# Stick-breaking branch: the later-key sum for the first key tile is formed on Pool and ACT and fed to the PE as one split operand, with changes to buffer overlays and waits

A Trainium2 kernel in raw Bass, reviewed for correctness before it was run.

## The reference

~~~python
import math
import jax, jax.numpy as jnp
from jax import lax
import numpy as np
D_MODEL = 1024
BATCH = 1
SEQ = 512
DEPTH = 2
DEC_BATCH = 1
DEC_SEQ = 64
PAST_LEN = 256
CHUNK = 64
QBLK = 128
HEAD_DIM = 64
N_HEADS = D_MODEL // 128
BRANCH_W = N_HEADS * HEAD_DIM
N_BRANCH = 3
N_IDX = 4
IDX_DIM = 64
TOPK_MAX = 256
ROT_DIM = HEAD_DIM // 4
ROPE_THETA = 500000.0
D_FF = ((8 * D_MODEL // 3 + 255) // 256) * 256
CONV_W = 3
FORGET_BIAS = 2.0
EPS = 1e-6
NEG = -1e30
IN_SIZES = (BRANCH_W, HEAD_DIM, HEAD_DIM, N_IDX * IDX_DIM, IDX_DIM, N_IDX,
            BRANCH_W, BRANCH_W, BRANCH_W,
            BRANCH_W, BRANCH_W, BRANCH_W, N_HEADS)
IN_W = sum(IN_SIZES)
kernel_name = 'hybrid_stream_encoder_dsa_stickbreak_fox_step'
def rmsnorm(x, g):
    xf = x.astype(jnp.float32)
    y = xf * lax.rsqrt(jnp.mean(xf * xf, axis=-1, keepdims=True) + EPS)
    return (y * g.astype(jnp.float32)).astype(x.dtype)
def rope(x, pos):
    half = ROT_DIM // 2
    freq = ROPE_THETA ** (-jnp.arange(half, dtype=jnp.float32) / half)
    ang = pos.astype(jnp.float32)[:, None] * freq[None, :]
    shape = (1, pos.shape[0]) + (1,) * (x.ndim - 3) + (half,)
    cos = jnp.cos(ang).reshape(shape)
    sin = jnp.sin(ang).reshape(shape)
    xr = x[..., :ROT_DIM].astype(jnp.float32)
    x1, x2 = xr[..., :half], xr[..., half:]
    rot = jnp.concatenate([x1 * cos - x2 * sin, x2 * cos + x1 * sin], axis=-1).astype(x.dtype)
    return jnp.concatenate([rot, x[..., ROT_DIM:]], axis=-1)
def sweep_queries(fn, q_pos, *q_arrays):
    T = q_pos.shape[0]
    if T <= QBLK:
        return fn(q_pos, *q_arrays)
    nb = T // QBLK
    def split(a):
        return jnp.moveaxis(a.reshape((a.shape[0], nb, QBLK) + a.shape[2:]), 1, 0)
    out = lax.map(lambda args: fn(*args), (q_pos.reshape(nb, QBLK),) + tuple(split(a) for a in q_arrays))
    out = jnp.moveaxis(out, 0, 1)
    return out.reshape((out.shape[0], T) + out.shape[3:])
def dsa_block(q_pos, q, qi, wi, k, v, ki, k_pos, topk):
    f32 = jnp.float32
    dots = jnp.einsum('bqhd,bkd->bqhk', qi.astype(f32), ki.astype(f32)) * IDX_DIM ** -0.5
    score = jnp.einsum('bqhk,bqh->bqk', jax.nn.relu(dots), wi.astype(f32))
    adm = (k_pos[None, :] // CHUNK) <= (q_pos[:, None] // CHUNK)
    score = jnp.where(adm[None], score, NEG)
    top_val, top_idx = lax.top_k(score, topk)
    valid = top_val > 0.5 * NEG
    gather = jax.vmap(lambda rows, idx: rows[idx])
    kg = gather(k, top_idx).astype(f32)
    vg = gather(v, top_idx).astype(f32)
    s = jnp.einsum('bqhd,bqkd->bhqk', q.astype(f32), kg) * HEAD_DIM ** -0.5
    s = jnp.where(valid[:, None], s, NEG)
    p = jax.nn.softmax(s, axis=-1)
    return jnp.einsum('bhqk,bqkd->bqhd', p, vg).astype(q.dtype)
def sb_block(q_pos, q, k, v, k_pos):
    f32 = jnp.float32
    z = jnp.einsum('bqhd,bkhd->bhqk', q.astype(f32), k.astype(f32)) * HEAD_DIM ** -0.5
    strict = k_pos[None, :] < q_pos[:, None]
    la = jnp.where(strict, jax.nn.log_sigmoid(-z), 0.0)
    after = lax.cumsum(la, axis=3, reverse=True) - la
    a = jnp.where(strict, jnp.exp(jax.nn.log_sigmoid(z) + after), 0.0)
    return jnp.einsum('bhqk,bkhd->bqhd', a, v.astype(f32)).astype(q.dtype)
def fox_block(q_pos, q, fq, k, v, fk, k_pos):
    f32 = jnp.float32
    s = jnp.einsum('bqhd,bkhd->bhqk', q.astype(f32), k.astype(f32)) * HEAD_DIM ** -0.5
    s = s + jnp.moveaxis(fq, 1, 2)[:, :, :, None] - jnp.moveaxis(fk, 1, 2)[:, :, None, :]
    causal = k_pos[None, :] <= q_pos[:, None]
    p = jax.nn.softmax(jnp.where(causal, s, NEG), axis=-1)
    return jnp.einsum('bhqk,bkhd->bqhd', p, v.astype(f32)).astype(q.dtype)
def token_mix(xn, past, w_in, b_f, w_branch, w_gate, w_out):
    B, T, _ = xn.shape
    L = T if past is None else past[0].shape[1] + T
    pos = jnp.arange(L - T, L)
    points = np.cumsum(IN_SIZES)[:-1].tolist()
    (a_q, a_k, a_v, i_q, i_k, i_w, b_q, b_k, b_v, c_q, c_k, c_v, c_f) = jnp.split(xn @ w_in, points, axis=-1)
    heads = lambda t: t.reshape(B, T, N_HEADS, HEAD_DIM)
    a_q = rope(heads(a_q), pos)
    a_k = rope(a_k, pos)
    i_q = rope(i_q.reshape(B, T, N_IDX, IDX_DIM), pos)
    i_k = rope(i_k, pos)
    i_w = i_w * N_IDX ** -0.5
    b_q, b_k, b_v = heads(b_q), heads(b_k), heads(b_v)
    c_q, c_k, c_v = heads(c_q), heads(c_k), heads(c_v)
    c_logf = jax.nn.log_sigmoid(c_f.astype(jnp.float32) + b_f.astype(jnp.float32))
    new_rows = (a_k, a_v, i_k, b_k, b_v, c_k, c_v, c_logf)
    if past is None:
        ka, va, kia, kb, vb, kc, vc, logf = new_rows
    else:
        ka, va, kia, kb, vb, kc, vc, logf = (jnp.concatenate([p_, n_], axis=1) for p_, n_ in zip(past, new_rows))
    k_pos = jnp.arange(L)
    topk = max(1, min(TOPK_MAX, L // 4))
    fk = jnp.cumsum(logf.astype(jnp.float32), axis=1)
    fq = fk[:, L - T:]
    o_a = sweep_queries(lambda qp, q, qi, wi: dsa_block(qp, q, qi, wi, ka, va, kia, k_pos, topk), pos, a_q, i_q, i_w)
    o_b = sweep_queries(lambda qp, q: sb_block(qp, q, kb, vb, k_pos), pos, b_q)
    o_c = sweep_queries(lambda qp, q, f: fox_block(qp, q, f, kc, vc, fk, k_pos), pos, c_q, fq)
    o = jnp.stack([o_a, o_b, o_c], axis=2).reshape(B, T, N_BRANCH, BRANCH_W)
    branch = jnp.einsum('btnw,nwd->btnd', o, w_branch)
    gate = jax.nn.sigmoid((xn @ w_gate).reshape(B, T, N_BRANCH, D_MODEL))
    return jnp.einsum('btnd,btnd->btd', gate, branch) @ w_out, new_rows
def conv_ffn(xn, conv_past, w_up, conv_w, conv_b, w_down):
    T = xn.shape[1]
    h = xn @ w_up
    hp = jnp.concatenate([conv_past.astype(h.dtype), h], axis=1)
    hc = conv_b + conv_w[0] * hp[:, 0:T]
    for i in range(1, CONV_W):
        hc = hc + conv_w[i] * hp[:, i:i + T]
    g, u = jnp.split(hc, 2, axis=-1)
    return (jax.nn.silu(g) * u) @ w_down, hp[:, -(CONV_W - 1):]
def trunk(x, past, norm_mix, w_in, b_f, w_branch, w_gate, w_out, norm_ffn, w_up, conv_w, conv_b, w_down, norm_final):
    per_layer = []
    for l in range(DEPTH):
        lp = None if past is None else tuple(c[l] for c in past[:-1])
        m, rows = token_mix(rmsnorm(x, norm_mix[l]), lp, w_in[l], b_f[l], w_branch[l], w_gate[l], w_out[l])
        x = x + m
        if past is None:
            conv_past = jnp.zeros((x.shape[0], CONV_W - 1, 2 * D_FF), x.dtype)
        else:
            conv_past = past[-1][l]
        f, conv_state = conv_ffn(rmsnorm(x, norm_ffn[l]), conv_past, w_up[l], conv_w[l], conv_b[l], w_down[l])
        x = x + f
        per_layer.append(rows + (conv_state,))
    new_state = tuple(jnp.stack(s, axis=0) for s in zip(*per_layer))
    return rmsnorm(x, norm_final), new_state
def setup_inputs(seed: int = 0) -> dict:
    key = jax.random.key(seed)
    ks = jax.random.split(key, 24)
    f32 = jnp.float32
    nrm = lambda k, shape, scale=1.0: scale * jax.random.normal(k, shape, f32)
    F2 = 2 * D_FF
    return {
        'x_prompt': nrm(ks[0], (BATCH, SEQ, D_MODEL)),
        'x_sample': nrm(ks[1], (DEC_BATCH, DEC_SEQ, D_MODEL)),
        'cache_a_k': nrm(ks[2], (DEPTH, DEC_BATCH, PAST_LEN, HEAD_DIM)),
        'cache_a_v': nrm(ks[3], (DEPTH, DEC_BATCH, PAST_LEN, HEAD_DIM)),
        'cache_a_idx_k': nrm(ks[4], (DEPTH, DEC_BATCH, PAST_LEN, IDX_DIM)),
        'cache_b_k': nrm(ks[5], (DEPTH, DEC_BATCH, PAST_LEN, N_HEADS, HEAD_DIM)),
        'cache_b_v': nrm(ks[6], (DEPTH, DEC_BATCH, PAST_LEN, N_HEADS, HEAD_DIM)),
        'cache_c_k': nrm(ks[7], (DEPTH, DEC_BATCH, PAST_LEN, N_HEADS, HEAD_DIM)),
        'cache_c_v': nrm(ks[8], (DEPTH, DEC_BATCH, PAST_LEN, N_HEADS, HEAD_DIM)),
        'cache_c_logf': jax.nn.log_sigmoid(FORGET_BIAS + nrm(ks[9], (DEPTH, DEC_BATCH, PAST_LEN, N_HEADS))),
        'state_ffn_conv': nrm(ks[10], (DEPTH, DEC_BATCH, CONV_W - 1, F2)),
        'norm_mix': 1.0 + nrm(ks[11], (DEPTH, D_MODEL), 0.02),
        'w_in': nrm(ks[12], (DEPTH, D_MODEL, IN_W), D_MODEL ** -0.5),
        'b_f': FORGET_BIAS + nrm(ks[13], (DEPTH, N_HEADS), 0.5),
        'w_branch': nrm(ks[14], (DEPTH, N_BRANCH, BRANCH_W, D_MODEL), BRANCH_W ** -0.5),
        'w_gate': nrm(ks[15], (DEPTH, D_MODEL, N_BRANCH * D_MODEL), D_MODEL ** -0.5),
        'w_out': nrm(ks[16], (DEPTH, D_MODEL, D_MODEL), D_MODEL ** -0.5),
        'norm_ffn': 1.0 + nrm(ks[17], (DEPTH, D_MODEL), 0.02),
        'w_up': nrm(ks[18], (DEPTH, D_MODEL, F2), D_MODEL ** -0.5),
        'conv_w': nrm(ks[19], (DEPTH, CONV_W, F2), CONV_W ** -0.5),
        'conv_b': nrm(ks[20], (DEPTH, F2), 0.02),
        'w_down': nrm(ks[21], (DEPTH, D_FF, D_MODEL), D_FF ** -0.5),
        'norm_final': 1.0 + nrm(ks[22], (D_MODEL,), 0.02),
    }
def reference(x_prompt, x_sample, cache_a_k, cache_a_v, cache_a_idx_k, cache_b_k, cache_b_v, cache_c_k, cache_c_v,
              cache_c_logf, state_ffn_conv, norm_mix, w_in, b_f, w_branch, w_gate, w_out, norm_ffn, w_up, conv_w,
              conv_b, w_down, norm_final):
    weights = (norm_mix, w_in, b_f, w_branch, w_gate, w_out, norm_ffn, w_up, conv_w, conv_b, w_down, norm_final)
    y_prompt, (p_a_k, p_a_v, p_a_idx_k, p_b_k, p_b_v, p_c_k, p_c_v, p_c_logf, p_ffn_conv) = trunk(x_prompt, None, *weights)
    past = (cache_a_k, cache_a_v, cache_a_idx_k, cache_b_k, cache_b_v, cache_c_k, cache_c_v, cache_c_logf, state_ffn_conv)
    y_sample, (s_a_k, s_a_v, s_a_idx_k, s_b_k, s_b_v, s_c_k, s_c_v, s_c_logf, s_ffn_conv) = trunk(x_sample, past, *weights)
    return (y_prompt, y_sample, p_a_k, p_a_v, p_a_idx_k, p_b_k, p_b_v, p_c_k, p_c_v, p_c_logf, p_ffn_conv,
            s_a_k, s_a_v, s_a_idx_k, s_b_k, s_b_v, s_c_k, s_c_v, s_c_logf, s_ffn_conv)
_drawn_inputs = setup_inputs
def setup_inputs(seed=0):
    import zlib
    import numpy as np
    out = dict(_drawn_inputs(seed))
    spreads = {}
    factors = {}
    for name, (base, spread) in spreads.items():
        noise = np.random.default_rng([zlib.crc32(name.encode()), seed]).standard_normal(out[name].shape)
        drawn = base * np.exp(spread * noise) if base else spread * noise
        out[name] = __import__('jax').numpy.asarray(drawn.astype(out[name].dtype))
    for name, factor in factors.items():
        out[name] = (out[name] * factor).astype(out[name].dtype)
    return out
~~~

## The kernel before

This version passed the check below.

Parts that the change does not touch are left out, as marked.

~~~python
from contextlib import ExitStack
import concourse.bass as bass
from concourse import mybir
F32 = mybir.dt.float32
F32R = mybir.dt.float32r
BF16 = mybir.dt.bfloat16
ALU = mybir.AluOpType
ACT = mybir.ActivationFunctionType
AX_X = mybir.AxisListType.X
P = 128
D_MODEL = 1024
KD = D_MODEL // P
LAYERS = 2
TP = 512
TS = 64
T = TP + TS
HALF = T // 2
PAST = 256
KEYS = T + PAST
HD = 64
HEADS = 8
IDX_HEADS = 4
D_FF = 2816
FT = D_FF // P
FH = FT // 2
CONV = 3
EPS = 1e-6
NEG = -1e30
TAKEN = -3e38
TOPK_P = 128
TOPK_S = 80
ROT = 16
SMALL = HD + IDX_HEADS + HEADS
QT = TP // P
U_KI, U_IQ, U_SMALL = 0, 1, 3
B, C, A = 0, 1, 2
U_Q = {B: 4, C: 28, A: 52}
U_V = {B: 8, C: 32}
U_K = {B: 12, C: 36}
U_G = {B: 16, C: 40, A: 56}
U_BR = {B: 24, C: 48, A: 64}
U_OUT = 68
U_UP = 76
U_DOWN = U_UP + 2 * FH
U_HALF = 2 * FH + 12
UNITS = U_UP + 2 * U_HALF
CHUNKS = 2 * UNITS
SPLIT_SLOTS = 4
RAW_SLOTS = 2
D_KI, D_IQ0, D_PASSED, D_SMALL = range(4)
D_Q = {B: 4, C: 37, A: 70}
D_V = {B: 8, C: 41}
D_K = {B: 9, C: 42}
D_G = {B: 13, C: 46, A: 74}
D_BR = {B: 29, C: 62, A: 90}
D_OUT = 98
D_UP = 106
D_DOWN = D_UP + 2 * FH
D_HALF = 2 * FH + KD
D_USES = D_UP + 2 * D_HALF
assert UNITS % RAW_SLOTS == 0 and CHUNKS % SPLIT_SLOTS == 0 and D_USES % 2 == 0 and D_UP % 2 == 0
C_ID, C_NTRI, C_NONE, C_ONE, C_ROT, C_COS, C_SIN, C_END = 0, 128, 256, 384, 512, 640, 640 + T, 640 + 2 * T
M_ID, M_SB, M_SBN, M_CA, M_CAN, M_SEL, M_END = 0, 128, 256, 320, 448, 576, 576 + HEADS * P
R_GM = 0
R_GF = R_GM + LAYERS * KD
R_GE = R_GF + LAYERS * KD
R_BF = R_GE + KD
R_CW = R_BF + LAYERS
R_CB = R_CW + LAYERS * 2 * FT * CONV
R_SS = R_CB + LAYERS * 2 * FT
R_END = R_SS + LAYERS * 2 * FT * 2
PAIRS = HEADS // 2
ROWS = (slice(0, HD), slice(HD, P))
ROOT_ROW, TURNED = 96, 97
YZX = ((0, 1024), (1024, 1920), (1920, 2944))
SP_Z, SP_S, SP_X = 1024, (1280, 1408, 1792), 1920
STAGE = ((0, 1024), (1024, 2048), (2048, 2560), (2560, 2944))
I_SEG = ((0, 512, 640), (1024, 384, 256), (1792, 256, 0))
I_SAMPLES = 2304
I_QT = (3, 2, 1)
I_ADDS = (2, 4, 6, 7)
DVE_STRIDE, ACT_STRIDE, POOL_STRIDE = 1024, 512, 128
TURNED_UNITS = (U_KI, U_IQ, U_IQ + 1) + tuple(U_Q[A] + j for j in range(4))
OTHER_HALF = U_HALF - UNITS
def encoder(nc, xT, w, const, masks, par, ki_past, v_past, bc_k_past, bc_v_past, lf_past,
            y, o_ki, o_k, o_v, o_av, o_lf, o_conv):
    with ExitStack() as ctx:
        def sb(name, shape, dt=F32):
            return ctx.enter_context(nc.sbuf_tensor(name, shape, dt))
        def shared(*groups):
            made, size = [], 0
            for group in groups:
                with ExitStack() as stage:
                    made += [stage.enter_context(nc.sbuf_tensor(n, s, d)) for n, s, d in group]
# ... lines 95 to 100 left out
                size = max(size, words)
            sb(groups[0][0][0] + "_space", [P, size])
            return made
        x = sb("x", [P, KD, T])
        xh = sb("xh", [P, KD, T], F32R)
        xl = sb("xl", [P, KD, T], F32R)
        q, k, v, g, _, oh, _, ol, ah, al = shared(
            [("q", [P, 4, T], F32), ("k", [P, 4, KEYS], F32), ("v", [P, 7, HEADS * HD], F32),
             ("g", [P, KD, T], F32)],
            [("over_q", [P, 4 * T], F32), ("oh", [P, 4, T], F32R), ("rest_of_k", [P, 4 * PAST], F32),
             ("ol", [P, 4, T], F32R)],
            [("ah", [P, FH, T], F32R), ("al", [P, FH, T], F32R)])
        k2, _, chosen = shared(
            [("k2", [P, 2, KEYS], F32)],
            [("over_k2", [P, KEYS], F32), ("chosen", [P, 1664], BF16)])
        av = sb("av", [P, 7, HD])
        z, hi, lo, sample_q = shared(
            [("z", [P, KD, T], F32)],
            [("hi", [P, 1920], F32R), ("lo", [P, 1920], F32R), ("sample_q", [P, PAIRS, 2 * TS], F32)])
        w1, w2, _, iq, sq, sumsq, hb, cv, at, _, hx, _, xp = shared(
            [("w1", [P, 2944], F32), ("w2", [P, 2944], F32)],
            [("over_w1", [P, 2944], F32), ("iq", [P, 2, T], F32), ("sq", [P, T], F32), ("sumsq", [P, T], F32)],
            [("hb", [P, 2, T + 4], F32), ("cv", [P, 2, T + 2], F32), ("at", [P, T], F32)],
            [("before_hx", [P, 2944 + 1920], F32), ("hx", [P, 1024], F32R)],
            [("before_xp", [P, 2944 + 2 * T], F32), ("xp", [P, KD, 2 * TS], F32R)])
        scores = sb("scores", [P, 1152])
        scores_s = sb("scores_s", [P, PAST + TS])
        top8 = sb("top8", [P, 4, 8])
        raw = [sb(f"raw{i}", [P, 1024]) for i in range(RAW_SLOTS)]
        wh = sb("wh", [P, SPLIT_SLOTS, 512], F32R)
        wl = sb("wl", [P, SPLIT_SLOTS, 512], F32R)
        tmp = sb("tmp", [P, T])
        rstd = sb("rstd", [P, T])
        rt = sb("rt", [P, 6])
# ... lines 135 to 154 left out
        dbank = [ctx.enter_context(nc.psum_tensor(f"d{i}", [P, 1024], F32)) for i in range(2)]
        ab = ctx.enter_context(nc.psum_tensor("ab", [P, 4, 512], F32))
# ... lines 157 to 163 left out
        def sem(name):
            return ctx.enter_context(nc.semaphore(name))
# ... lines 166 to 173 left out
            "shifted", "norms", "acc_ready", "lns", "rstd_ready", "iq1_taken", "xh_ready"))
        xl_ready = [sem("xl_even"), sem("xl_odd")]
        first_squares, last_square, last_sum = sem("first_squares"), sem("last_square"), sem("last_sum")
        first_half, last_x, samples_paired = sem("first_half"), sem("last_x"), sem("samples_paired")
        roped = sem("roped")
        past_i, past_b, past_c = sem("past_i"), sem("past_b"), sem("past_c")
        v_taken, v_ready, small_turned, small_taken = sem("v_taken"), sem("v_ready"), sem("small_turned"), sem("small_taken")
        logf_mm, ly_ready, lt_ready, logf_ready, fparts_ready = map(sem, (
            "logf_mm", "ly_ready", "lt_ready", "logf_ready", "fparts_ready"))
        dots, relus, idx_added, chosen_ready = map(sem, ("dots", "relus", "idx_added", "chosen_ready"))
        zs, soft, sp_his, sp_los, sp_los_pool, late, sufs, atts = map(sem, (
            "zs", "soft", "sp_his", "sp_los", "sp_los_pool", "late", "sufs", "atts"))
        sample_apart, sp_hxs = sem("sample_apart"), sem("sp_hxs")
        ss, maxes, exps, scaled, turned, pts = map(sem, ("ss", "maxes", "exps", "scaled", "turned", "pts"))
        pvs, o_ready, oh_ready, ol_ready, gates_ready = map(sem, ("pvs", "o_ready", "oh_ready", "ol_ready", "gates_ready"))
        z_ready, gate_lns, gate_subs = sem("z_ready"), sem("gate_lns"), sem("gate_subs")
        hb_ready, taps, conv_done, silu_done, act_ready, ah_ready, al_ready = map(sem, (
            "hb_ready", "taps", "conv_done", "silu_done", "act_ready", "ah_ready", "al_ready"))
        st_ki, st_k, st_v, st_small, st_lf, st_conv, st_y = map(sem, (
            "st_ki", "st_k", "st_v", "st_small", "st_lf", "st_conv", "st_y"))
        layer_stored = sem("layer_stored")
        conv_rows, y_ready = sem("conv_rows"), sem("y_ready")
        dve_steps, act_steps, pool_steps = sem("dve_steps"), sem("act_steps"), sem("pool_steps")
        START = 1
        FROM_ONE = (dfree[0], dfree[1], conv_done, act_ready, al_ready)
# ... lines 199 to 230 left out
        @block.sync
        def _(sp):
            sp.dma_start(pr[:], par).then_inc(s_par, 16)
            sp.dma_start(x[:, 0, :], xT[:, 0, :]).then_inc(s_x[0], 16)
            sp.dma_start(raw[0][:], w[0]).then_inc(landed[0], 16)
            for j in range(1, KD):
                sp.dma_start(x[:, j, :], xT[:, j, :]).then_inc(s_x[j], 16)
            sp.dma_start(raw[1][:], w[1]).then_inc(landed[1], 16)
            sp.dma_start(cf[:, 0:C_COS], const[:, 0:C_COS]).then_inc(s_const, 16)
            for u in range(2, LAYERS * UNITS):
                sp.wait_ge(low_done, 2 * u - 2)
                sp.dma_start(raw[u % 2][:], w[u]).then_inc(landed[u % 2], 16)
                if u == 2:
                    for a, rows in in_rows(const[:, C_COS:C_END]):
                        sp.dma_start(cf[a:a + 8, C_COS:C_END], rows).then_inc(s_angles, 16)
                    sp.dma_start(w1[:, 0:M_END], masks).then_inc(s_masks, 16)
                if u % UNITS == 3:
                    l = u // UNITS
                    if l:
                        sp.wait_ge(idx_added, l * 8)
                    for a, rows in in_rows(ki_past[l:l + 1].rearrange("a p t n -> (a p) t n")):
                        sp.dma_start(k2[a:a + 8, :, T:KEYS], rows).then_inc(past_k2, 16)
                if u % UNITS == 9:
                    l = u // UNITS
                    sp.wait_ge(roped, l * 8 + 1)
                    for a, rows in in_rows(o_ki[l:l + 1].rearrange("a p n -> (a p) n")):
                        sp.dma_start(rows, ki[a:a + 8]).then_inc(st_ki, 16)
            for half in range(2):
                for j in range(KD):
                    sp.wait_ge(y_ready, KD * half + j + 1)
                    a = HALF * half
                    sp.dma_start(y[:, j, a:a + HALF], z[:, j, a:a + HALF]).then_inc(st_y, 16)
            sp.wait_ge(st_y, 32 * KD)
            sp.wait_ge(st_ki, 256 * LAYERS)
        @block.gpsimd
        def _(pool):
            n = [0]
            def square(j):
                if j == 0:
                    pool.tensor_tensor(sumsq[:], x[:, 0, :], x[:, 0, :], ALU.mult).then_inc(pool_steps, 1)
                    n[0] += 1
                    return
                if j > 1:
                    pool.wait_ge(pool_steps, n[0])
                pool.tensor_tensor(sq[:], x[:, j, :], x[:, j, :], ALU.mult).then_inc(pool_steps, 1)
                n[0] += 1
                pool.wait_ge(pool_steps, n[0])
                pool.tensor_tensor(sumsq[:], sumsq[:], sq[:], ALU.add).then_inc(pool_steps, 1)
                n[0] += 1
            def low_z(l, kk):
                pool.wait_ge(xh_ready, (l * 3 + 1) * KD + kk + 1)
                pool.tensor_tensor(xl[:, kk, :], z[:, kk, :], xh[:, kk, :].bitcast(F32), ALU.subtract).then_inc(xl_ready[1], 1)
            for l in range(LAYERS):
                pool.wait_ge(small_taken, l + 1)
# ... lines 285 to 288 left out
                for m in (B, C):
                    for j in (2, 3):
                        wait_taken(pool, l, D_K[m] + j)
                    pool.dma_start(o_k[2 * l + m:2 * l + m + 1].rearrange("a p t n -> (a p) t n"), k[:, :, 0:T]).then_inc(st_k, 16)
                    pool.wait_ge(v_ready, l * 2 + m + 1)
                    apart(pool)
                    ov = o_v[2 * l + m:2 * l + m + 1]
                    pool.dma_start(ov[:, 0:TP, :].rearrange("a (t p) n -> (a p) t n", p=P), v[:, 0:4, :]).then_inc(st_v, 16)
                    pool.dma_start(ov[:, TP:T, :].rearrange("a p n -> (a p) n"), v[0:TS, 4, :]).then_inc(st_v, 16)
                    if m == B:
                        for p in range(PAIRS):
                            pool.wait_ge(sp_his, l * PAIRS + p + 1)
                            pool.tensor_tensor(lo[:, 0:1024], w1[:, 0:1024], hi[:, 0:1024].bitcast(F32),
                                               ALU.subtract).then_inc(sp_los_pool, 1)
                for kk in range(1, KD, 2):
                    low_z(l, kk)
                for j in range(KD - 1):
                    wait_taken(pool, l, D_OUT + j)
                    square(j)
                pool.wait_ge(pool_steps, n[0])
                pool.sem_inc(acc_ready, 1)
                for f in range(2):
                    with pool.Fori(0, FH) as i:
                        pool.wait_ge(ah_ready, l * FT + f * FH + i + 1)
                        pool.tensor_tensor(al[:, bass.ds(i, 1), :].rearrange("p a n -> p (a n)"), at[:],
                                           ah[:, bass.ds(i, 1), :].rearrange("p a n -> p (a n)").bitcast(F32),
                                           ALU.subtract).then_inc(al_ready, 1)
                for j in range(KD - (l == LAYERS - 1)):
                    d = D_DOWN + j
# ... lines 318 to 331 left out
        def _(act):
# ... lines 333 to 339 left out
            def high_part(before, units_before, c, in_half=0):
# ... lines 341 to 345 left out
                if v_ + in_half in TURNED_UNITS:
                    act.activation(as_turned(wh[:, c % SPLIT_SLOTS, :], 0), as_stored(stored, 0), ACT.Copy)
                    act.activation(as_turned(wh[:, c % SPLIT_SLOTS, :], 1), as_stored(stored, 1), ACT.Copy).then_inc(high_done, 1)
                else:
                    act.activation(wh[:, c % SPLIT_SLOTS, :], stored, ACT.Copy).then_inc(high_done, 1)
            def shift(tile, half):
                for a in range(0, P, 32):
                    b = a + 32 if a % 64 == 0 else a - 32
                    ins = act.activation(half[a:a + 32, :], tile[b:b + 32, :], ACT.Copy)
                ins.then_inc(shifted, 1)
            def rsqrt_of(count, part=slice(0, T)):
                act.wait_ge(norms, count)
                act.activation(rstd[:, part], norm_both[:, part], ACT.Ln, bias=eps[:], scale=1.0 / D_MODEL).then_inc(lns, 1)
                act.wait_ge(lns, count)
                act.activation(rstd[:, part], rstd[:, part], ACT.Exp, scale=-0.5).then_inc(rstd_ready, 1)
            def round_x(kk, gain):
                act.activation(xh[:, kk, :], x[:, kk, :], ACT.Copy, scale=gain).then_inc(xh_ready, 1)
            def round_z(l, kk):
                act.wait_ge(z_ready, l * KD + kk + 1)
                act.activation(xh[:, kk, :], z[:, kk, :], ACT.Copy).then_inc(xh_ready, 1)
            def gate_ln(l, m, h):
                wait_taken(act, l, D_G[m] + 2 * h)
                part = tmp[:]
                act.activation(part, g[:, h, :], ACT.Abs).then_inc(act_steps, 1)
                steps[0] += 1
                act.wait_ge(act_steps, l * ACT_STRIDE + steps[0])
                act.activation(part, part, ACT.Exp, scale=-1.0).then_inc(act_steps, 1)
                steps[0] += 1
                act.wait_ge(act_steps, l * ACT_STRIDE + steps[0])
                act.activation(part, part, ACT.Ln, bias=1.0).then_inc(gate_lns, 1)
            def gate_exp(l, m, h):
                act.wait_ge(gate_subs, l * 24 + 8 * m + h + 1)
# ... lines 378 to 387 left out
            for kk in range(KD):
                act.activation(z[:, kk, :] if kk else sumsq[:], x[:, kk, :], ACT.Square).then_inc(first_squares, 1)
                if kk in (4, 5):
                    high_part(0, 0, kk)
            for l in range(LAYERS):
# ... lines 393 to 400 left out
                act.dma_start(clf, lf_past[l:l + 1].rearrange("a p n -> (a p) n")).then_inc(past_i, 16)
                act.dma_start(k[:, :, T:KEYS], bc_k_past[2 * l:2 * l + 1].rearrange("a p t n -> (a p) t n")).then_inc(past_b, 16)
                act.dma_start(v[:, 5:7, :], bc_v_past[2 * l:2 * l + 1].rearrange("a (t p) n -> (a p) t n", p=P)).then_inc(past_b, 16)
                wait_taken(act, l, D_KI)
# ... lines 405 to 420 left out
                for m in (B, C, A):
                    if m == C:
                        act.wait_ge(chunks, chunks_done(l, 2 * U_BR[B] + KD))
                        act.dma_start(k[:, :, T:KEYS], bc_k_past[2 * l + 1:2 * l + 2].rearrange("a p t n -> (a p) t n")).then_inc(past_c, 16)
                        act.dma_start(v[:, 5:7, :], bc_v_past[2 * l + 1:2 * l + 2].rearrange("a (t p) n -> (a p) t n", p=P)).then_inc(past_c, 16)
                    if m == C:
# ... lines 427 to 454 left out
                    for p in range(PAIRS):
                        cg = 2 * U_G[m] + 4 * p
                        if m == B:
# ... lines 458 to 475 left out
                            def weigh(s):
                                act.wait_ge(sufs, t3 + s + 1)
                                if p:
                                    act.wait_ge(pvs, l * 3 * PAIRS + p)
                                a, b = YZX[s]
                                act.activation(w2[:, a:b], slot_of(m, s), ACT.Exp).then_inc(atts, 1)
                            if p:
                                high_parts(l, cg + 3)
# ... lines 484 to 486 left out
                                if p == 0:
                                    high_parts(l, cg + n_)
                            high_parts(l, cg + 3)
                            if p:
                                gate_ln(l, m, 2 * p - 1)
                            high_parts(l, cg + 4)
                            soft_abs(2)
                            soft_exp(2)
                            soft_ln(2)
                            if p:
                                gate_exp(l, m, 2 * p - 1)
                            high_parts(l, cg + 5)
                            gate_ln(l, m, 2 * p)
                            weigh(0)
                            weigh(1)
                            gate_exp(l, m, 2 * p)
                            weigh(2)
                            high_parts(l, cg + 6)
                            continue
                        first_pair = m == C and p == 0
                        t4 = l * 8 * PAIRS + 4 * (PAIRS * (m - C if m == C else 1) + p)
                        def exp_step(s):
                            act.wait_ge(maxes, t4 + s + 1)
                            if not first_pair:
                                act.wait_ge(turned, t4 - 4 + s + 1)
# ... lines 512 to 530 left out
                        def turn_step(s):
# ... lines 532 to 535 left out
                            o = 512 if s == 3 else 0
                            act.activation(w2[:, a:b], dbank[1 - gate_bank(m)][:, o:o + b - a], ACT.Copy).then_inc(pts, 1)
                        if m == C or p:
                            high_parts(l, cg + (0 if p == 0 else 2))
# ... lines 540 to 590 left out
                def silu(f, i):
                    act.wait_ge(conv_done, START + 2 * (l * FT + f * FH + i) + 1)
                    act.activation(cv[:, 0, :], cv[:, 0, :], ACT.Silu).then_inc(silu_done, 1)
                def round_a(f, i):
                    act.wait_ge(act_ready, START + l * FT + f * FH + i + 1)
                    act.activation(ah[:, bass.ds(i, 1), :].rearrange("p a n -> p (a n)"), at[:], ACT.Copy).then_inc(ah_ready, 1)
                def up_pair(f, i):
                    ffn_high(f, i, 1)
# ... lines 599 to 627 left out
        def _(dve):
# ... lines 629 to 631 left out
            def step(ins):
                ins.then_inc(dve_steps, 1)
                steps[0] += 1
            def settle():
                dve.wait_ge(dve_steps, base[0] + steps[0])
            def low_part(before, c, in_half=0):
# ... lines 638 to 640 left out
                if c // 2 + in_half in TURNED_UNITS:
                    dve.tensor_tensor(as_turned(lows, 0), as_stored(stored, 0), as_turned(highs, 0), ALU.subtract)
                    dve.tensor_tensor(as_turned(lows, 1), as_stored(stored, 1), as_turned(highs, 1), ALU.subtract).then_inc(low_done, 1)
                else:
                    dve.tensor_tensor(lows, stored, highs, ALU.subtract).then_inc(low_done, 1)
# ... lines 646 to 752 left out
            def pair_samples():
                dve.tensor_copy(xp[:, :, 0:TS], xh[:, :, TP:T].bitcast(F32))
                dve.tensor_copy(xp[:, :, TS:2 * TS], xl[:, :, TP:T].bitcast(F32)).then_inc(samples_paired, 1)
            def constants():
                dve.wait_ge(s_masks, 16)
# ... lines 758 to 762 left out
            for l in range(LAYERS):
# ... lines 764 to 771 left out
                dve.wait_ge(chunks, chunks_done(l, 6))
                dve.scalar_tensor_tensor(iq[:, 1, :], iq1_both, 0.125, rstd[:], ALU.mult, ALU.mult).then_inc(iq1_taken, 1)
                pair_samples()
                low_parts(l, 9)
# ... lines 776 to 809 left out
                dve.tensor_scalar(z[0:HEADS, 0, 0:TP], ab[0:HEADS, 1, :], bias, -1.0, ALU.add, ALU.mult)
                dve.tensor_scalar(z[0:HEADS, 0, TP:T], ab[0:HEADS, 2, 0:TS], bias, -1.0, ALU.add, ALU.mult).then_inc(ly_ready, 1)
                step(dve.memset(one8, 1.0))
                low_parts(l, 14)
# ... lines 814 to 819 left out
                def forget_sums():
# ... lines 821 to 825 left out
                    settle()
                def forget_part(part):
                    step(dve.tensor_copy(part16, nf))
                    settle()
# ... lines 830 to 835 left out
                def index_adds(pair, s):
                    dve.wait_ge(relus, l * 8 + 4 * pair + s + 1)
                    for i in range(2 if s < 3 else 1):
# ... lines 839 to 843 left out
                        if pair or i:
                            dve.wait_ge(idx_added, l * 14 + (7 * pair + I_ADDS[s] - 1 if i else I_ADDS[s]))
                            dve.scalar_tensor_tensor(dst, src, wt, dst, ALU.mult, ALU.add).then_inc(idx_added, 1)
                        else:
                            dve.tensor_scalar(dst, src, wt, None, ALU.mult).then_inc(idx_added, 1)
                for m in (B, C, A):
# ... lines 850 to 864 left out
                        low_parts(l, 2 * U_Q[m] + 2 * j + 5)
                        if m == A and j:
                            rope(l, 2 + j, q[:, j - 1, :], scores[:, T * ((j - 1) % 2):T * ((j - 1) % 2) + T])
                        if m == A and j == 2:
                            max_step(l, m, 0, 0)
                    if m == B:
                        dve.wait_ge(idx_added, l * 14 + 14)
                        step(dve.tensor_copy(w1[0:TS, 0:PAST + TS], scores_s[TS:P, :]))
                        settle()
                        step(dve.tensor_tensor(scores_s[0:TS, :], scores_s[0:TS, :], w1[0:TS, 0:PAST + TS], ALU.add))
                        for end in (256, 640, 1152):
                            step(dve.memset(scores[0:64, end - 64:end], NEG))
                        step(dve.memset(chosen[:], 0.0))
                        settle()
                        step(dve.memset(chosen[0:64, 64:128], NEG))
                        step(dve.memset(chosen[0:TS, 1344:1408], NEG))
                        settle()
                    if m != A:
                        for n in range(7):
                            low_parts(l, 2 * U_V[m] + 4 + n)
                            if m == B and n == 0:
                                forget_sums()
                            if m == B and n in (1, 2, 3):
                                forget_part(n - 1)
                        dve.wait_ge(chunks, chunks_done(l, 2 * U_V[m] + 8))
# ... lines 890 to 893 left out
                        settle()
                        dve.scalar_tensor_tensor(v[0:TS, 4, :], values[0:TS, 0:512], rt[0:TS, 5:6], v[0:TS, 4, :], ALU.mult, ALU.add).then_inc(dfree[D_V[m] % 2], 1)
                        dve.memset(v[64:P, 4, :], 0.0).then_inc(v_ready, 1)
                        low_parts(l, 2 * U_V[m] + 7 + 4)
# ... lines 898 to 930 left out
                    for p in range(PAIRS):
                        cg = 2 * U_G[m] + 4 * p
                        if m == B:
                            if p:
                                gate_take(l, m, 2 * p - 1)
                            low_parts(l, cg + 3)
                            if p:
                                take_output(l, m, p - 1)
                                sums_of(l, p)
                            if p:
                                gate_sub(l, m, 2 * p - 1)
                            gate_take(l, m, 2 * p)
                            plus(l, p, 2)
                            dve.tensor_copy(hx[:], w1[:, SP_X:SP_X + 1024]).then_inc(sp_hxs, 1)
                            low_parts(l, cg + 4)
                            dve.wait_ge(late, l * PAIRS + p + 1)
                            dve.tensor_tensor(lo[:, 0:1024], w1[:, SP_X:SP_X + 1024], hx[:].bitcast(F32), ALU.subtract).then_inc(sp_los, 1)
                            gate_sub(l, m, 2 * p)
                            low_parts(l, cg + 5)
                            if p == PAIRS - 1:
                                dve.wait_ge(st_k, 16 * (2 * l + m + 1))
                                for o in range(p):
                                    split_high(o)
                            top_round(2 * p)
                            if p < PAIRS - 1:
                                top_round(2 * p + 1)
                            low_parts(l, cg + 6)
                            continue
# ... lines 959 to 1034 left out
                for j in range(KD):
# ... lines 1036 to 1040 left out
                    dve.wait_ge(chunks, chunks_done(l, 2 * U_OUT + 2 * j + 2))
                    dve.tensor_tensor(x[:, j, :], x[:, j, :], dv[d % 2], ALU.add).then_inc(dfree[d % 2], 1)
                    if j < KD - 1:
                        low_parts(l, 2 * U_OUT + 2 * j + 5)
# ... lines 1045 to 1049 left out
                dve.wait_ge(last_square, l + 1)
                dve.tensor_tensor(sumsq[:], sumsq[:], tmp[:], ALU.add).then_inc(last_sum, 1)
                low_parts(l, 2 * U_OUT + 2 * KD + 3)
                step(dve.memset(hb[:, :, 0:2], 0.0))
# ... lines 1054 to 1058 left out
                def take_up(f, i, s):
# ... lines 1060 to 1063 left out
                    dve.tensor_copy(hb[:, s, 514:516], pr[:, bass.ds(R_SS + 2 * (l * 2 * FT + row), 2)])
                    dve.tensor_tensor(hb[:, s, 516:580], hv[:, 512:576], rstd[:, 512:576], ALU.mult).then_inc(hb_ready, 1)
                    dve.tensor_tensor(conv_out[:, bass.ds(row, 1), :].rearrange("p a (b n) -> p (a b) n", n=2),
                                      hv[:, 448:576].rearrange("p (b n) -> p b n", n=64)[:, :, 62:64],
                                      rstd[:, 448:576].rearrange("p (b n) -> p b n", n=64)[:, :, 62:64], ALU.mult).then_inc(dfree[s], 1)
                def convolve(f, i, s):
# ... lines 1070 to 1072 left out
                    dve.scalar_tensor_tensor(cv[:, s, :], hb[:, s, 1:T + 3], pr[:, bass.ds(R_CW + CONV * row + 1, 1)],
                                             cv[:, s, :], ALU.mult, ALU.add).then_inc(dve_steps, 1)
                    dve.wait_ge(dve_steps, now + 1)
                    dve.scalar_tensor_tensor(cv[:, s, :], hb[:, s, 0:T + 2], pr[:, bass.ds(R_CW + CONV * row, 1)],
                                             cv[:, s, :], ALU.mult, ALU.add).then_inc(conv_done, 1)
                for f in range(2):
                    with dve.Fori(0, FH) as i:
# ... lines 1080 to 1134 left out
        def _(pe):
# ... lines 1136 to 1229 left out
            for l in range(LAYERS):
# ... lines 1231 to 1279 left out
                for m in (B, C, A):
# ... lines 1281 to 1283 left out
                    if m == B:
                        Y_AT = ((1, 0), (3, 384))
# ... lines 1286 to 1309 left out
                        def sums_y():
                            for i in range(2):
                                for part, last in ((hi, False), (lo, True)):
# ... lines 1313 to 1316 left out
                                    ins = pe.matmul(ab[:, i, 384:512], ntri, sp3, start=False, stop=last, skip_group_check=True)
                            ins.then_inc(sufs, 1)
                        def sums_z():
                            for part, last in ((hi, False), (lo, True)):
                                for i in range(2):
                                    pe.matmul(ab[:, 2 + i, 0:256], ntri, part[:, SP_Z + 512 * i:SP_Z + 512 * i + 256], start=False, stop=False, skip_group_check=True)
                                    pe.matmul(ab[:, 2 + i, P:256], none, part[:, 512 * i + 384:512 * i + 512], start=False, stop=last, skip_group_check=True)
                                for j, after in enumerate(((), (2, 0), (0,))):
                                    ins = pe.matmul(sample_at[j], ntri, part[:, SP_S[j]:SP_S[j] + P], start=False, stop=last and not after, skip_group_check=True)
                                    for u in after:
                                        ins = pe.matmul(sample_at[j], none, part[:, SP_S[u]:SP_S[u] + P], start=False, stop=last and u == 0, skip_group_check=True)
                            ins.then_inc(sufs, 1)
                        def later_x():
                            for i in range(2):
                                for part in (hi, lo):
                                    o = spare[:, 512 * i:512 * i + 512]
                                    pe.matmul(o[:, P:512], none, part[:, 512 * i:512 * i + 384], start=False, stop=False, skip_group_check=True)
                                    pe.matmul(o[:, 2 * P:512], none, part[:, SP_Z + 512 * i:SP_Z + 512 * i + 256], start=False, stop=False, skip_group_check=True)
                                    ins = pe.matmul(o[:, 3 * P:512], none, part[:, 512 * i + 384:512 * i + 512], start=False, stop=False, skip_group_check=True)
                            ins.then_inc(late, 1)
                        def sums_x():
                            for part, last in ((hx, False), (lo, True)):
                                for i in range(2):
                                    ins = pe.matmul(spare[:, 512 * i:512 * i + 512], ntri, part[:, 512 * i:512 * i + 512], start=False, stop=last, skip_group_check=True)
                            ins.then_inc(sufs, 1)
                        def values(p):
                            for t in range(4):
                                n = TP - t * P
                                for i, r in enumerate(ROWS):
                                    a = (SP_X + 512 * i, 512 * i, SP_Z + 512 * i, 512 * i + 384)[t]
                                    pe.matmul(spare[r, t * P:TP], val(2 * p + i, t), w2[:, a:a + n], start=t == 0, stop=t == 3, skip_group_check=True)
# ... lines 1348 to 1377 left out
                        for p in range(PAIRS):
# ... lines 1379 to 1386 left out
                            else:
# ... lines 1388 to 1390 left out
                                logits_z(p)
                                pe.wait_ge(atts, t3)
                                values(p - 1)
                                gate_blocks(l, m, 2 * p, range(0, 4))
                                pe.wait_ge(o_ready, l * 3 * PAIRS + p)
                                logits_x(p)
                                gate_blocks(l, m, 2 * p, range(4, 8))
                            pe.wait_ge(sp_los_pool, b + 1)
                            pe.wait_ge(sp_los, 2 * b + 1)
                            sums_y()
                            sums_z()
                            pe.wait_ge(sp_hxs, b + 1)
                            later_x()
                            gate_blocks(l, m, 2 * p + 1, range(0, 3))
                            pe.wait_ge(sp_los, 2 * b + 2)
                            sums_x()
                            gate_blocks(l, m, 2 * p + 1, range(3, 8))
                        pe.wait_ge(atts, l * 3 * PAIRS + 3 * PAIRS)
                        values(PAIRS - 1)
                    else:
                        base4 = l * 8 * PAIRS + 4 * PAIRS * (0 if m == C else 1)
                        def keys(r, p):
                            return k2[r, 0, :] if m == A else k[r, p, :]
                        def bias(out, h, t, n):
                            if m == A:
# ... lines 1416 to 1443 left out
                        def scores_samples(p):
# ... lines 1445 to 1447 left out
                            if m == A:
                                pe.matmul(ab[:, 2, 0:384], ident2, chosen[:, 1280:1664], start=False, stop=True, skip_group_check=True).then_inc(ss, 1)
                                return
                            sel = cb[:, M_SEL + 2 * p * P + TS:M_SEL + 2 * p * P + TS + P]
# ... lines 1452 to 1651 left out
def kernel(x_prompt, x_sample, cache_a_k, cache_a_v, cache_a_idx_k, cache_b_k, cache_b_v, cache_c_k, cache_c_v,
# ... lines 1653 to 1695 left out
    for name, a in ins.items():
        arrays[f"in_{name}"] = np.ascontiguousarray(a)
        args[name] = nc.dram_tensor(f"in_{name}", a.shape, F32, kind="ExternalInput").ap()
    for name, s in outs.items():
        args[name] = nc.dram_tensor(f"out_{name}", s, F32, kind="ExternalOutput").ap()
# ... lines 1701 to 1713 left out
~~~

## The change

For the first key tile, the stick-breaking branch needs the sum of softplus values over all later key tiles, and `later_x` used to multiply the high and low halves of three separate tiles by the all-minus-ones matrix. The change adds those tiles elementwise first, on Pool, in the Y part of `w1`. ACT rounds the sum to `r1h`, Pool leaves the remainder in `r1l`, and twelve matmuls per pair become four. `r1h` borrows the space of `chosen`, whose initial fill moves to branch C, and DVE may reuse `lo` as soon as `sums_z` has finished.

~~~diff
--- before.py
+++ after.py
@@ -109,17 +109,19 @@
              ("g", [P, KD, T], F32)],
             [("over_q", [P, 4 * T], F32), ("oh", [P, 4, T], F32R), ("rest_of_k", [P, 4 * PAST], F32),
              ("ol", [P, 4, T], F32R)],
             [("ah", [P, FH, T], F32R), ("al", [P, FH, T], F32R)])
-        k2, _, chosen = shared(
+        k2, _, r1h, _, chosen = shared(
             [("k2", [P, 2, KEYS], F32)],
+            [("under_r1h", [P, KEYS], F32), ("r1h", [P, 2, 384], F32R)],
             [("over_k2", [P, KEYS], F32), ("chosen", [P, 1664], BF16)])
         av = sb("av", [P, 7, HD])
         z, hi, lo, sample_q = shared(
             [("z", [P, KD, T], F32)],
             [("hi", [P, 1920], F32R), ("lo", [P, 1920], F32R), ("sample_q", [P, PAIRS, 2 * TS], F32)])
-        w1, w2, _, iq, sq, sumsq, hb, cv, at, _, hx, _, xp = shared(
+        w1, w2, r1l, _, iq, sq, sumsq, hb, cv, at, _, hx, _, xp = shared(
             [("w1", [P, 2944], F32), ("w2", [P, 2944], F32)],
+            [("r1l", [P, 2, 512], F32R)],
             [("over_w1", [P, 2944], F32), ("iq", [P, 2, T], F32), ("sq", [P, T], F32), ("sumsq", [P, T], F32)],
             [("hb", [P, 2, T + 4], F32), ("cv", [P, 2, T + 2], F32), ("at", [P, T], F32)],
             [("before_hx", [P, 2944 + 1920], F32), ("hx", [P, 1024], F32R)],
             [("before_xp", [P, 2944 + 2 * T], F32), ("xp", [P, KD, 2 * TS], F32R)])
@@ -182,8 +184,9 @@
             "logf_mm", "ly_ready", "lt_ready", "logf_ready", "fparts_ready"))
         dots, relus, idx_added, chosen_ready = map(sem, ("dots", "relus", "idx_added", "chosen_ready"))
         zs, soft, sp_his, sp_los, sp_los_pool, late, sufs, atts = map(sem, (
             "zs", "soft", "sp_his", "sp_los", "sp_los_pool", "late", "sufs", "atts"))
+        r1_sums, r1_highs, r1_lows = sem("r1_sums"), sem("r1_highs"), sem("r1_lows")
         sample_apart, sp_hxs = sem("sample_apart"), sem("sp_hxs")
         ss, maxes, exps, scaled, turned, pts = map(sem, ("ss", "maxes", "exps", "scaled", "turned", "pts"))
         pvs, o_ready, oh_ready, ol_ready, gates_ready = map(sem, ("pvs", "o_ready", "oh_ready", "ol_ready", "gates_ready"))
         z_ready, gate_lns, gate_subs = sem("z_ready"), sem("gate_lns"), sem("gate_subs")
@@ -299,8 +302,17 @@
                         for p in range(PAIRS):
                             pool.wait_ge(sp_his, l * PAIRS + p + 1)
                             pool.tensor_tensor(lo[:, 0:1024], w1[:, 0:1024], hi[:, 0:1024].bitcast(F32),
                                                ALU.subtract).then_inc(sp_los_pool, 1)
+                            b = l * PAIRS + p
+                            sp = w1[:, 0:2048].rearrange("p (s i n) -> p s i n", s=2, i=2)
+                            pool.wait_ge(sp_los_pool, b + 1)
+                            pool.tensor_tensor(sp[:, 0, :, 256:384], sp[:, 0, :, 256:384], sp[:, 0, :, 384:512], ALU.add).then_inc(r1_sums, 1)
+                            pool.wait_ge(sp_los, 2 * b + 1)
+                            pool.wait_ge(r1_sums, 2 * b + 1)
+                            pool.tensor_tensor(sp[:, 0, :, 128:384], sp[:, 0, :, 128:384], sp[:, 1, :, 0:256], ALU.add).then_inc(r1_sums, 1)
+                            pool.wait_ge(r1_highs, b + 1)
+                            pool.tensor_tensor(r1l[:, :, 0:384], sp[:, 0, :, 0:384], r1h[:].bitcast(F32), ALU.subtract).then_inc(r1_lows, 1)
                 for kk in range(1, KD, 2):
                     low_z(l, kk)
                 for j in range(KD - 1):
                     wait_taken(pool, l, D_OUT + j)
@@ -495,8 +507,10 @@
                             soft_ln(2)
                             if p:
                                 gate_exp(l, m, 2 * p - 1)
                             high_parts(l, cg + 5)
+                            act.wait_ge(r1_sums, 2 * (l * PAIRS + p) + 2)
+                            act.activation(r1h[:], w1[:, 0:1024].rearrange("p (i n) -> p i n", i=2)[:, :, 0:384], ACT.Copy).then_inc(r1_highs, 1)
                             gate_ln(l, m, 2 * p)
                             weigh(0)
                             weigh(1)
                             gate_exp(l, m, 2 * p)
@@ -873,8 +887,10 @@
                         settle()
                         step(dve.tensor_tensor(scores_s[0:TS, :], scores_s[0:TS, :], w1[0:TS, 0:PAST + TS], ALU.add))
                         for end in (256, 640, 1152):
                             step(dve.memset(scores[0:64, end - 64:end], NEG))
+                        settle()
+                    if m == C:
                         step(dve.memset(chosen[:], 0.0))
                         settle()
                         step(dve.memset(chosen[0:64, 64:128], NEG))
                         step(dve.memset(chosen[0:TS, 1344:1408], NEG))
@@ -942,9 +958,9 @@
                             gate_take(l, m, 2 * p)
                             plus(l, p, 2)
                             dve.tensor_copy(hx[:], w1[:, SP_X:SP_X + 1024]).then_inc(sp_hxs, 1)
                             low_parts(l, cg + 4)
-                            dve.wait_ge(late, l * PAIRS + p + 1)
+                            dve.wait_ge(sufs, 3 * (l * PAIRS + p) + 2)
                             dve.tensor_tensor(lo[:, 0:1024], w1[:, SP_X:SP_X + 1024], hx[:].bitcast(F32), ALU.subtract).then_inc(sp_los, 1)
                             gate_sub(l, m, 2 * p)
                             low_parts(l, cg + 5)
                             if p == PAIRS - 1:
@@ -1327,13 +1343,10 @@
                                         ins = pe.matmul(sample_at[j], none, part[:, SP_S[u]:SP_S[u] + P], start=False, stop=last and u == 0, skip_group_check=True)
                             ins.then_inc(sufs, 1)
                         def later_x():
                             for i in range(2):
-                                for part in (hi, lo):
-                                    o = spare[:, 512 * i:512 * i + 512]
-                                    pe.matmul(o[:, P:512], none, part[:, 512 * i:512 * i + 384], start=False, stop=False, skip_group_check=True)
-                                    pe.matmul(o[:, 2 * P:512], none, part[:, SP_Z + 512 * i:SP_Z + 512 * i + 256], start=False, stop=False, skip_group_check=True)
-                                    ins = pe.matmul(o[:, 3 * P:512], none, part[:, 512 * i + 384:512 * i + 512], start=False, stop=False, skip_group_check=True)
+                                for part in (r1h, r1l):
+                                    ins = pe.matmul(spare[:, 512 * i + P:512 * i + 512], none, part[:, i, 0:384], start=False, stop=False, skip_group_check=True)
                             ins.then_inc(late, 1)
                         def sums_x():
                             for part, last in ((hx, False), (lo, True)):
                                 for i in range(2):
@@ -1399,8 +1412,9 @@
                             pe.wait_ge(sp_los, 2 * b + 1)
                             sums_y()
                             sums_z()
                             pe.wait_ge(sp_hxs, b + 1)
+                            pe.wait_ge(r1_lows, b + 1)
                             later_x()
                             gate_blocks(l, m, 2 * p + 1, range(0, 3))
                             pe.wait_ge(sp_los, 2 * b + 2)
                             sums_x()
~~~

## The check

The check is the build for the chip, then a run in the instruction-level simulator with its race detector on. The run must end, and the outputs must be finite and agree with the reference within bounds. The ways it can end:

A. it passes
B. a data race: two accesses to the same memory (SBUF, PSUM or DRAM) that nothing orders, a PSUM bank conflict among them
C. a semaphore race: a wait that different increments can meet, or an increment or clear that is not ordered with a wait and can change what the wait sees
D. deadlock or hang: instructions wait on each other for ever, whether the build finds the cycle, the simulator stops, or the run times out
E. NaN or inf turns up in an output or on the way
F. wrong values: finite, but they differ from the reference by more than the check allows
G. a read of memory that was never written or still holds another tile's data, or an access out of bounds
H. the build refuses the kernel: no space, an operand or instruction that the hardware rules do not allow, or a check of the builder such as low-precision accumulation
I. the chip stops the program with an error

## The review, before the run

**Index arithmetic.** `values` gives the layout: tile 1 at `512*i` (384 columns, queries 128..511), tile 2 at `SP_Z + 512*i` (256 columns) and tile 3 at `512*i+384` (128 columns).
- The first Pool add puts tile 3 into columns 256:384, which are queries 384..511.
- The second adds `sp[:, 1, :, 0:256]`, that is `w1` 1024:1280 and 1536:1792, into columns 128:384, which are queries 256..511. It stops short of the sample blocks at 1280, 1408 and 1792.
- The product lands at `spare[:, 512*i+P:512*i+512]`, 384 wide, the region the old three matmuls covered. The sign still comes from `none`.

**`r1l` over `w1[:, 0:1024]`.** This is an exact in-place overlay: element (i, n) sits at `512*i+n` in both.
- Pool's `lo` subtraction finishes first (`sp_los_pool, b + 1`).
- The second add waits for the first (`r1_sums, 2 * b + 1`) and for the Z data (`sp_los, 2 * b + 1`).
- ACT reads after `r1_sums` 2b+2, and Pool overwrites after `r1_highs`.
- PE reads after `r1_lows`. The next writer of `w1` Y is ACT's softplus for pair p+1. It follows `weigh(2)`, which waits for `sufs` 3b+3, incremented by `sums_x` after `later_x`.
- `sums_y` and `sums_z` read `hi` and `lo`, not `w1`, so changing Y does not disturb them.

**`r1h` over the second half of `k2`.** It starts at word 832 and takes 768 of 832 words.
- The index dots that use `k2` are complete before ACT's relus. The wait on `r1_sums` also carries DVE's history through `sp_los`, including `idx_added` 14.
- Rewriting for pair p+1 follows `weigh(2)` of pair p, so PE and Pool have finished reading `r1h`.
- The `chosen` memset in C comes after DVE has taken C's queries from PE, which is after the last `later_x`.

**`lo[:, 0:1024]`.** DVE now waits `sufs, 3 * (l * PAIRS + p) + 2`. There are three increments per pair, so this value means `sums_z` is done. `later_x` no longer reads `lo`, so the earlier release is sound. `plus` and the `hx` copy still precede `later_x` through `sp_hxs`. `split_high` overwrites `k` space, and the logits that read it precede `sums_y`.

**Deadlock.** PE waits for `r1_lows`, which needs Pool, then ACT's `r1h`.
- ACT reaches `r1h` after `high_parts(l, cg + 5)`. With four slots that needs chunk cg+1, consumed by `gate_blocks(..., range(4, 8))` before `sums_y`.
- `gate_exp` of 2p-1 needs DVE's `gate_sub`, which comes before DVE's new wait.
- Pool's sums need only DVE and Pool. No cycle closes.
- `high_parts(l, cg + 6)`, which needs chunk cg+2, stays after `weigh(2)`.

**Counts.** Per pair there are two `r1_sums`, one `r1_highs` and one `r1_lows`. The offsets 2b+1, 2b+2 and b+1 hold over both layers. Each semaphore has one incrementing engine, and its successive increments are ordered. The number of `step` calls per layer is unchanged.

**Build.** The unpacking order matches the added groups, and neither shared space grows. Shapes are [P,2,128], [P,2,256] and [P,2,384]. Both matmul operands are written as F32R, as `hi` and `lo` are. Pool touches no PSUM, as the Trainium skill's PSUM page requires.

**Uninitialised reads.** `r1h` is fully written. Only the written columns 0:384 of `r1l` are read.

**Numerics.** Adding in fp32 and then splitting into high and low keeps the former accuracy to fp32 rounding.

**Least trust.** The `chosen` fill moves into C, after its query loop. A selection stored into `chosen` earlier, in the hidden lines, would be erased. Branch B performs rounds 0 to 7. The prompt needs 128/8 = 16 and the samples 80/8 = 10, so no selection is final in B. A store inside C's query loop is the only exposure, and it seems unlikely.

Chances: A 83%, B 5%, C 1%, D 3%, E 1%, F 4%, G 1%, H 2%, I 0%.

Forecast: A

## The result

The version failed with a data race.

~~~text
RaceCondition: Single-core race (core 0)
READ(hx) without proper synchronization with prior op WRITE(hx) which is DVE instruction #156, but this READ is only synchronized with DVE instructions through #155.
Prior Instruction I-4231 : DVE TensorCopy wait:S[dve_steps]>=41 out=[dt.float32r@hx_set:[[1024, 128], [1, 1024]]] in=[dt.float32@w1_set+1920:[[2944, 128], [1, 1024]]]  update:S[sp_hxs]++1
Current Instruction I-4235 : DVE TensorTensor wait:S[sufs]>=2 out=[dt.float32r@lo_set:[[1920, 128], [1, 1024]]] in=[dt.float32@w1_set+1920:[[2944, 128], [1, 1024]], dt.float32@hx_set:[[1024, 128], [1, 1024]]] op=AluOpType.subtract  update:S[sp_los]++1
~~~

## The repair

A later version passed the same check. Against the failing version:

~~~diff
--- before.py
+++ after.py
@@ -954,18 +954,19 @@
                                 take_output(l, m, p - 1)
                                 sums_of(l, p)
                             if p:
                                 gate_sub(l, m, 2 * p - 1)
                             gate_take(l, m, 2 * p)
                             plus(l, p, 2)
                             dve.tensor_copy(hx[:], w1[:, SP_X:SP_X + 1024]).then_inc(sp_hxs, 1)
                             low_parts(l, cg + 4)
                             dve.wait_ge(sufs, 3 * (l * PAIRS + p) + 2)
+                            dve.wait_ge(sp_hxs, l * PAIRS + p + 1)
                             dve.tensor_tensor(lo[:, 0:1024], w1[:, SP_X:SP_X + 1024], hx[:].bitcast(F32), ALU.subtract).then_inc(sp_los, 1)
                             gate_sub(l, m, 2 * p)
                             low_parts(l, cg + 5)
                             if p == PAIRS - 1:
                                 dve.wait_ge(st_k, 16 * (2 * l + m + 1))
                                 for o in range(p):
                                     split_high(o)
                             top_round(2 * p)
                             if p < PAIRS - 1:
~~~

## Why

**The fault.** In branch B, DVE writes `hx` and later reads it back:

`dve.tensor_copy(hx[:], w1[:, SP_X:SP_X + 1024]).then_inc(sp_hxs, 1)`

`dve.tensor_tensor(lo[:, 0:1024], w1[:, SP_X:SP_X + 1024], hx[:].bitcast(F32), ALU.subtract).then_inc(sp_los, 1)`

Both instructions are on one engine, but program order alone does not order the second's read behind the first's write. Some wait must carry the copy's completion back to DVE.

Before the change, `dve.wait_ge(late, l * PAIRS + p + 1)` did that through PE. PE executed `pe.wait_ge(sp_hxs, b + 1)`, then `later_x()`, whose last matmul incremented `late`. Seeing `late` at b+1 therefore implied that `sp_hxs` had reached b+1, so the copy was done. The same wait also kept `lo` from being overwritten while `later_x` still read it. It did two jobs.

The change replaced it with `dve.wait_ge(sufs, 3 * (l * PAIRS + p) + 2)`. `sufs` is incremented once each by `sums_y`, `sums_z` and `sums_x`, so 3b+2 is met by `sums_z` of pair b. In PE's order `sums_y()` and `sums_z()` stand before `pe.wait_ge(sp_hxs, b + 1)`. The waits printed just before them are for `sp_los_pool` b+1 and `sp_los` 2b+1, neither of which covers the copy, so nothing shown keeps `sums_z` from finishing before the `hx` copy does. The new wait covers the reuse of `lo` and nothing about `hx`.

**The message.** The reading instruction waits for `S[sufs]>=2`. Since 3b+2 = 2 gives b = 0, this is layer 0, pair 0. The writer is DVE instruction #156, and what the reader is synchronized with reaches only #155, one short of the copy. The operands match: the copy reads `w1_set+1920` (`SP_X`) into `hx`, and the subtraction reads both. The `low_parts(l, cg + 4)` between them evidently added no wait that covers the copy.

**The repair.** It adds one line, `dve.wait_ge(sp_hxs, l * PAIRS + p + 1)`, just before the subtraction. `sp_hxs` rises once per pair when the copy completes, so b+1 means that this pair's copy has landed. This is a cure, because it supplies the missing order. It cannot hang, since the copy stands earlier in DVE's own queue. The `sufs` wait stays and is still needed for `lo`.

The rest of the change has nothing to do with this report: the Pool additions, `r1h` and `r1l`, the shortened `later_x`, and the move of the `chosen` fill. The repair leaves all of it as it was, and the repaired version passes.

**Not settled.** Which operation #155 is lies in lines left out. The report shows one race, at the first pair, so it says nothing about later pairs, although the same lines run for each. Going back to the wait on `late` would also have restored this order, at the price of waiting for `later_x` (not run).

## On a chip

The order is really missing, since the Trainium skill's VectorE page says that the DRAIN does not make a same-engine read-after-write safe and reports stale tails measured on trn2; a stale `hx` here would make `hx` plus `lo` differ from the value they split. The same page says that one intervening DVE operation removed the staleness, and the `low_parts` call, together with the wait for PE, may hide it here. Nothing shown measures this pair of instructions on a chip, so actual harm is possible but not established.

## The review in hindsight

The review gave B 5% and passed over the fault in its `lo` paragraph: "`later_x` no longer reads `lo`, so the earlier release is sound." It treated the replaced wait as guarding only the reuse of `lo`, and did not list the other operands of the instruction behind that wait. Its next sentence, "`plus` and the `hx` copy still precede `later_x` through `sp_hxs`", follows `sp_hxs` to PE but not to DVE's own read of `hx`.

The lines that point to the fault are printed; the waits inside `low_part`, which might have covered the copy, are not. The subtraction names `hx[:].bitcast(F32)` as an input, and the copy that writes it stands just above. In PE's loop `sums_z()` comes before `pe.wait_ge(sp_hxs, b + 1)` and `later_x()` after it, so `late` carries the copy and `sufs` at 3b+2 does not. That DVE needs a wait on its own earlier writes shows in the printed `settle()` calls and in `dve.wait_ge(dve_steps, now + 1)` in `convolve`.

Its finding that 3b+2 means `sums_z` is done, with `lo` free, was correct; it answered only half the question.

## What to carry to other kernels

When a wait is replaced by an earlier one, list every operand of the instructions behind it, inputs as well as outputs, and find for each the wait that orders it now. A wait on another engine may also be what orders an engine behind its own earlier write, because that other engine had waited for the write. Check where the new semaphore's increment stands relative to that other engine's own waits. On VectorE, program order and the DRAIN do not replace such a wait.
